# A change to a kernel

A Trainium2 kernel in Tile. Each change is traced through the code before it is run; then its result is given, and at the end why.

## The inputs

From the reference program:

~~~python
D_MODEL = 1024
BATCH = 1
SEQ = 512
DEPTH = 2
GRID_W = 64
CTX_LEN = 256
ROPE_THETA = 10000.0
NORM_EPS = 1e-6
SUBLN_EPS = 1e-5
LN_EPS = 1e-5
Q_BLOCK = 128
A_GROUPS = 8
A_WIDTH = D_MODEL // 2
A_GROUP_DIM = A_WIDTH // A_GROUPS
A_CHUNK = 128
B_HEADS = 4
B_HEAD_DIM = 64
B_V_DIM = 2 * B_HEAD_DIM
B_WIDTH = B_HEADS * B_V_DIM
B_QK = B_HEADS * 2 * B_HEAD_DIM
EVEN_IN = 3 * A_WIDTH + 2 * B_QK + 2 * B_WIDTH
EVEN_MIX = A_WIDTH + B_WIDTH
EVEN_SPLITS = (A_WIDTH, 2 * A_WIDTH, 3 * A_WIDTH, 3 * A_WIDTH + B_QK,
               3 * A_WIDTH + 2 * B_QK, 3 * A_WIDTH + 2 * B_QK + B_WIDTH)
C_HEADS = 8
C_NOPE = 128
C_ROPE = 64
C_V = 128
C_Q_RANK = 256
C_KV_RANK = 128
C_WIDTH = C_HEADS * C_V
ODD_IN = C_Q_RANK + C_KV_RANK + C_ROPE + C_WIDTH
ODD_SPLITS = (C_Q_RANK, C_Q_RANK + C_KV_RANK, C_Q_RANK + C_KV_RANK + C_ROPE)
N_EVEN = (DEPTH + 1) // 2
N_ODD = DEPTH // 2
kernel_name = 'hybrid_gmlp_diffattn_mla_prefix_dit'
F32 = jnp.float32
~~~

The reference program's inputs, by name, type and shape:

~~~text
x: float32 [1, 512, 1024]
c: float32 [1, 1024]
ctx: float32 [1, 256, 1024]
c_ctx: float32 [1024]
norm_w: float32 [2, 1024]
ada_w: float32 [2, 1024, 3072]
ada_b: float32 [2, 3072]
even_w_in: float32 [1, 1024, 3584]
a_ws: float32 [1, 8, 128, 128]
a_bs: float32 [1, 8, 128]
a_ln_w: float32 [1, 512]
a_ln_b: float32 [1, 512]
b_lq1: float32 [1, 64]
b_lk1: float32 [1, 64]
b_lq2: float32 [1, 64]
b_lk2: float32 [1, 64]
b_subln_w: float32 [1, 128]
even_w_out: float32 [1, 1024, 1024]
odd_w_in: float32 [1, 1024, 1472]
c_q_norm_w: float32 [1, 256]
c_wq_b: float32 [1, 256, 1536]
c_kv_norm_w: float32 [1, 128]
c_wkv_b: float32 [1, 128, 2048]
odd_w_out: float32 [1, 1024, 1024]
final_w: float32 [1024]
~~~

## The kernel

This version passes the check below. Parts that the changes do not touch are left out, as marked.

~~~python
import math
from contextlib import ExitStack
import numpy as np
import concourse.bass as bass
import concourse.tile as tile
from concourse import mybir
from concourse.masks import make_identity
from concourse._compat import with_exitstack
F32 = mybir.dt.float32
F32R = mybir.dt.float32r
AF = mybir.ActivationFunctionType
ALU = mybir.AluOpType
AX = mybir.AxisListType
PSUM = bass.MemoryType.PSUM
P = 128
D = 1024
NL = 512
NC_ = 256
# ... lines 19 to 24 stand in the diff
    nc = tc.nc
    PE, ACT, DVE, POOL, SP = nc.tensor, nc.scalar, nc.vector, nc.gpsimd, nc.sync
    cst = ctx.enter_context(tc.tile_pool(name="cst", bufs=1))
    wp = ctx.enter_context(tc.tile_pool(name="wp", bufs=4))
    sp = ctx.enter_context(tc.tile_pool(name="sp", bufs=2))
    ps_mm = ctx.enter_context(tc.tile_pool(name="ps_mm", bufs=2, space=PSUM))
    ps_s = ctx.enter_context(tc.tile_pool(name="ps_s", bufs=2, space=PSUM))
    ps_t = ctx.enter_context(tc.tile_pool(name="ps_t", bufs=2, space=PSUM))
    n_ = [0]
    def nm(s):
        n_[0] += 1
        return f"{s}_{n_[0]}"
    def pool(name, side):
        return tc.alloc_tile_pool(name=name, bufs=1, side=side, reuse_waits="tile")
    def til(pl, shape, dt, tag, bufs=1):
        return pl.tile(shape, dt, tag=tag, name=nm(tag), bufs=bufs)
    def mm_ps():
        return ps_mm.tile([P, 512], F32, tag="mm", name=nm("mm"))
    def tr_ps():
        return ps_t.tile([P, 512], F32, tag="tr", name=nm("tr"))
    def small(n=8):
        return sp.tile([P, n], F32, tag=f"s{n}", name=nm("s"), bufs=12 if n == 8 else 2)
    def split(src, h, l, scale=None, eng=None):
        if scale is None:
            ACT.activation(h, src, AF.Copy)
            (eng or DVE).tensor_tensor(l, src, h.bitcast(F32), op=ALU.subtract)
        else:
            ACT.activation(h, src, AF.Copy, scale=scale)
            DVE.scalar_tensor_tensor(l, src, scale, h.bitcast(F32), op0=ALU.mult, op1=ALU.subtract)
    def mm3(ps, lhs, rhs, first, last):
        (lh, ll), (rh, rl) = lhs, rhs
        PE.matmul(ps, lh, rh, start=first, stop=False)
        PE.matmul(ps, lh, rl, start=False, stop=False)
        PE.matmul(ps, ll, rh, start=False, stop=last)
    def const(name, shape):
        t = cst.tile(shape, F32, name=name + "_sb")
        SP.dma_start(t, a[name])
        return t
    cvec = const("cvec", [P, 8, 2])
    p_xt = pool("xt", "left")
    p_mix = pool("mix", "left")
    p_in = pool("in", "right")
    def load_ada(pl, ch, q, bufs):
# ... lines 68 to 79 stand in the diff
    make_identity(nc, ident)
    ones = cst.tile([P, 1], F32, name="ones")
    DVE.memset(ones, 1.0)
    mhalf = cst.tile([P, 32], F32, name="mhalf")
    DVE.memset(mhalf, -0.5)
    def rsqrt(dst, src, n):
        POOL.tensor_tensor(dst, src, mhalf[:, :n], op=ALU.pow)
    csil = cst.tile([P, 8, 2], F32, name="csil")
    ACT.activation(csil, cvec, AF.Silu)
    AD = cst.tile([P, 2, 6, 4, 2], F32, name="AD")
    gT = cst.tile([P, 2, 8, 2], F32, name="gT")
    def shift_of(li, kt, v):
        return AD[:, li, kt // 2, kt % 2, v:v + 1]
    def ada_acc(acc, w, kts, nv, first):
        for i, kt in enumerate(kts):
            for v in range(nv):
                if first and i == 0:
                    DVE.tensor_scalar(acc[:, v, :], w[:, i, :], csil[:, kt, v:v + 1], None, op0=ALU.mult)
# ... lines 98 to 111 stand in the diff
            DVE.scalar_tensor_tensor(gT[:, li, 2 * j:2 * j + 2, :], AD[:, li, j, 2:4, :], 1.0,
# ... lines 113 to 133 stand in the diff
            for b in range(4):
                PE.transpose(ps[:, b * P:(b + 1) * P], AD[:, li, 4 + j, b, v:v + 1].to_broadcast([P, P]), ident)
            DVE.tensor_copy(g[:, j * 512:(j + 1) * 512], ps)
    def ssq_quarter(xt, acc, j, t0, n):
        for t in range(t0, t0 + n):
            jk = sp.tile([P, 256], F32, tag="junk", name=nm("junk"))
            ACT.activation(jk, xt[:, t, :], AF.Square, accum_out=acc[:, t * 4 + j:t * 4 + j + 1])
    def rstd_of(acc, t0, n):
        s = small(8)
        DVE.tensor_reduce(s[:, :n], acc[:, t0 * 4:(t0 + n) * 4].rearrange("p (t j) -> p t j", j=4), axis=AX.X, op=ALU.add)
        r = small(8)
        DVE.tensor_scalar(s[:, :n], s[:, :n], 1.0 / D, 1e-6, op0=ALU.mult, op1=ALU.add)
        rsqrt(r[:, :n], s[:, :n], n)
        return r
    def rows_of(pl, r, n):
        rb = til(pl, [P, n * P], F32, f"rb{n}")
        ps = tr_ps()
        for t in range(n):
            PE.transpose(ps[:, t * P:(t + 1) * P], r[:, t:t + 1].to_broadcast([P, P]), ident)
        DVE.tensor_copy(rb, ps[:, :n * P])
        return rb
    def modulate(pl, li, xt, j, rb, xh, xl, v):
        t0, n = ((0, 4), (4, 2))[v]
        cols = slice(t0 * P, (t0 + n) * P)
        for i in range(2):
            kt = 2 * j + i
            ps = tr_ps()
            for t in range(n):
                PE.transpose(ps[:, t * P:(t + 1) * P], xt[:, t0 + t, i * P:(i + 1) * P], ident)
            m = til(pl, [P, NL], F32, "xm", 2)[:, :n * P]
            DVE.scalar_tensor_tensor(m, ps[:, :n * P], gT[:, li, kt, v:v + 1], rb, op0=ALU.mult, op1=ALU.mult)
# ... lines 165 to 181 stand in the diff
            for i in range(2):
                t = 2 * p + i
                for kt in range(8):
                    XH, XL = XT[kt // 2]
                    s = (slice(None), kt % 2, slice(t * P, (t + 1) * P))
# ... lines 187 to 194 stand in the diff
            for kt in range(8):
                XH, XL = XT[kt // 2]
                s = (slice(None), kt % 2, slice(t0, t0 + n))
                mm3(ps[:, :n], (h[:, kt, :], l[:, kt, :]), (XH[s], XL[s]), kt == 0, kt == 7)
            res.append(ps[:, :n])
        return res
    SPANS = ((0, NL), (NL, NC_))
    def rope(pl, raw, dst):
        sh = til(pl, [P, NL], F32, "sh")
        DVE.stream_shuffle(sh, raw, ROT)
        POOL.tensor_tensor(dst, raw, cos, op=ALU.mult)
        POOL.tensor_tensor(sh, sh, sin, op=ALU.mult)
        DVE.tensor_tensor(dst, dst, sh, op=ALU.add)
    def half(r0):
        return slice(r0, r0 + 64)
    def stack_q(pl, q, n):
        qs = til(pl, [P, 2, n], F32R, "qs", 2)
        for m in range(2):
            a_, b_ = half(64 * m), half(64 - 64 * m)
            ACT.activation(qs[a_, m, :], q[a_, :n], AF.Copy)
            DVE.tensor_tensor(qs[b_, m, :], q[a_, :n], qs[a_, m, :].bitcast(F32), op=ALU.subtract)
        return qs
    def softmax_exp(S, e, sm, col, K):
        nmx = small(8)
        v = S if K == NT else S[:, :1, :]
        w = 384 if K == NT else 256
        DVE.tensor_reduce(nmx[:, :1], v[:, :, :w], axis=AX.XY, op=ALU.max, negate=True)
        ACT.activation(e.rearrange("p (c k) -> p c k", k=w), v[:, :, :w], AF.Exp, bias=nmx[:, :1],
# ... lines 223 to 228 stand in the diff
        for t in (4, 5):
# ... lines 230 to 238 stand in the diff
        S = ps_s.tile([P, 2, 512], F32, tag="S", name=nm("S"))
        avb += [S[:, c, :] for c in range(2)]
    XT = [tuple(til(p_xt, [P, 2, NT], F32R, f"x{s}{j}") for s in "hl") for j in range(4)]
    for j in range(4):
        xh, xl = XT[j]
        for v in range(2):
# ... lines 245 to 251 stand in the diff
                s = (slice(None), i, slice(t * P, (t + 1) * P))
                mm3(avb[t], (xh[s], xl[s]), (wh[:, i, :], wl[:, i, :]), j == 0 and i == 0, j == 3 and i == 1)
    p_in.release()
    p_a = pool("pa", "right")
    p_ad = pool("ad", "right")
    cos = const("cos", [P, NL])
    sin = const("sin", [P, NL])
    absT = const("absT", [P, 8])
    subw = const("subw", [P, 1])
    lqk = const("lqk", [P, 4, 64])
    lnwb = til(p_a, [P, 2, 512], F32, "lnwb")
    SP.dma_start(lnwb, a["lnwb"])
    DVE.tensor_scalar(subw, subw, 1.0 - LAM_INIT, None, op0=ALU.mult)
    nlam = cst.tile([P, 1], F32, name="nlam")
    lpr = sp.tile([P, 2, 64], F32, tag="junk", name="lpr")
    DVE.tensor_tensor(lpr, lqk[:, 0::2, :], lqk[:, 1::2, :], op=ALU.mult)
    lsum = small(8)
    DVE.tensor_reduce(lsum[:, :2], lpr, axis=AX.X, op=ALU.add)
# ... lines 270 to 278 left out
    for b in range(2):
        def ev(p, ps, b=b):
            ACT.activation(au[b][:, 2 * p:2 * p + 2, :], ps, AF.Gelu)
# ... lines 282 to 284 left out
    for t in range(6):
        st = small(8)
# ... lines 287 to 299 left out
    for g in range(8):
        ps = mm_ps()
# ... lines 302 to 304 left out
        u = au[g // 4][:, :, (g % 4) * 64:(g % 4 + 1) * 64]
        DVE.scalar_tensor_tensor(u, o, absT[:, g:g + 1], u,
                                 op0=ALU.add, op1=ALU.mult)
    for j in range(4):
        ada_later(1, j, 2)
    for j in range(2):
        ada_later(1, 4 + j, 1)
    for b in range(2):
        def ev(p, ps, b=b):
            z = sp.tile([P, 2, 256], F32, tag="z", name=nm("z"))
            ACT.activation(z, ps, AF.Silu)
            POOL.tensor_tensor(au[b][:, 2 * p:2 * p + 2, :], au[b][:, 2 * p:2 * p + 2, :], z, op=ALU.mult)
        proj_tok(XT, load_w256(wch[8 + 2 * b:10 + 2 * b]), range(3), ev)
    p_ad.release()
    p_a.release()
    p_b = pool("pb", "right")
    ob = []
# ... lines 322 to 335 stand in the diff
        KS = til(p_b, [P, 2, NT], F32R, "ks", 2)
        KL = til(p_b, [P, NT], F32R, "kl", 2)
        for m in range(2):
            a_, b_ = half(64 * m), half(64 - 64 * m)
# ... lines 340 to 345 stand in the diff
            es = []
            for i in range(2):
                qt = 2 * pair + i
                e0, e1 = (til(p_b, [P, K], F32, "e", 6) for _ in range(2))
                sm = small(8)
                for m in range(2):
                    S = ps_s.tile([P, 2, 512], F32, tag="S", name=nm("S"))
                    for c, k0, n in s_chunks(K):
                        PE.matmul(S[:, c, :n], QS[:, m, qt * P:(qt + 1) * P], KS[:, m, k0:k0 + n], start=True, stop=False)
# ... lines 355 to 365 stand in the diff
                ps = tr_ps()
                for i in range(2):
                    for q in range(2):
                        PE.transpose(ps[:, i * 256 + q * P:i * 256 + (q + 1) * P],
                                     es[q][:, (2 * j + i) * P:(2 * j + i + 1) * P], ident)
                pv = ps.rearrange("p (i n) -> p i n", i=2)
                ah.append(til(p_b, [P, 2, 256], F32R, "ah", 4))
                al.append(til(p_b, [P, 2, 256], F32R, "al", 4))
                split(pv, ah[j], al[j])
            ps = tr_ps()
            for j, kt in enumerate(kts):
                s = (slice(None), kt, slice((h % 2) * P, (h % 2 + 1) * P))
                mm3(ps[:, :256], (V[0][s], V[1][s]), (ah[j // 2][:, j % 2, :], al[j // 2][:, j % 2, :]), j == 0, j == len(kts) - 1)
            ACT.activation(ob[h // 2][:, h % 2, pair * 256:(pair + 1) * 256], ps[:, :256], AF.Copy)
        o = ob[h // 2][:, h % 2, :]
        sq = til(p_b, [P, NT], F32, "e", 6)
        ACT.activation(sq, o, AF.Square)
        ps = tr_ps()
# ... lines 384 to 391 stand in the diff
                PE.transpose(ps[:, t * P:(t + 1) * P], r[:, t0 + t:t0 + t + 1].to_broadcast([P, P]), ident)
            s = slice(t0 * P, (t0 + n) * P)
            DVE.scalar_tensor_tensor(o[:, s], o[:, s], subw, ps[:, :n * P], op0=ALU.mult, op1=ALU.mult)
    for hp in range(2):
        V = tuple(til(p_b, [P, 6, 256], F32R, "v", 3) for _ in range(2))
        def ev(p, ps, V=V):
            split(ps, V[0][:, 2 * p:2 * p + 2, :], V[1][:, 2 * p:2 * p + 2, :])
        proj_tok(XT, load_w256(wch[12 + 2 * hp:14 + 2 * hp]), range(3), ev)
        ob.append(til(p_mix, [P, 2, NT], F32, "ob", 2))
        for h in (2 * hp, 2 * hp + 1):
            diff_head(h, V)
    p_b.release()
    p_res = pool("res", "right")
    p_mt = pool("mt", "right")
    MT = [None] * 4
    xres = []
    for hp in range(2):
        MT[2 + hp] = tuple(til(p_mt, [P, 2, NT], F32R, "mt", 8) for _ in range(2))
# ... lines 410 to 416 stand in the diff
            split(o, MT[2 + hp][0][:, i, :], MT[2 + hp][1][:, i, :])
    for b in range(2):
        MT[b] = tuple(til(p_mt, [P, 2, NT], F32R, "mt", 8) for _ in range(2))
        for i in range(2):
            for t0, n in ((0, 4), (4, 2)):
                ps = tr_ps()
                for t in range(n):
                    PE.transpose(ps[:, t * P:(t + 1) * P], au[b][:, t0 + t, i * P:(i + 1) * P], ident)
                s = slice(t0 * P, (t0 + n) * P)
                split(ps[:, :n * P], MT[b][0][:, i, s], MT[b][1][:, i, s])
    for j in range(4):
        t = til(p_res, [P, 6, 256], F32, "xr", 4)
        SP.dma_start(t, a["x"][j])
        xres.append(t)
    acc = small(24)
    p_mix.release()
    p_xt.release()
    p_wo = pool("wo", "right")
    gate0 = [til(p_wo, [P, D], F32, "gate", 2) for _ in range(2)]
    for v in range(2):
        gate_rows(gate0[v], 0, v)
    def even_out(j, w, pairs):
        def ev(p, ps):
            y = sp.tile([P, 2, 256], F32, tag="z", name=nm("y"))
            g = gate0[p // 2][:, j * 256:(j + 1) * 256].unsqueeze(1).to_broadcast([P, 2, 256])
            DVE.tensor_tensor(y, ps, g, op=ALU.mult)
            x_ = xres[j][:, 2 * p:2 * p + 2, :]
            POOL.tensor_tensor(x_, x_, y, op=ALU.add)
# ... lines 445 to 460 stand in the diff
    p_n.release()
    p_wo.release()
    p_mt.release()
    p_ol = pool("ol", "right")
# ... lines 465 to 511 stand in the diff
            PE.transpose(ps[:, t * P:(t + 1) * P], ckv[:, t0 + t, :], ident)
# ... lines 513 to 551 stand in the diff
                h = 4 * hq + k
                PE.matmul(ps[:, k * P:(k + 1) * P], wqT[h // 4][:, h % 4, i * P:(i + 1) * P], wkT[:, h, :],
# ... lines 554 to 562 stand in the diff
            s = (slice(None), i, slice(hp * P, (hp + 1) * P))
# ... lines 564 to 581 stand in the diff
            QRs.append(rope_queries(h // 2 + 1))
        if h < 7:
            QNs.append(latent_queries(h + 1))
        QR, QN = QRs[h // 2], QNs[h]
        osp = til(p_c2, [P, 2, NL], F32R, "op", 1)
        for pair in range(2):
            es = []
            for q in range(2):
                qs = slice((2 * pair + q) * P, (2 * pair + q + 1) * P)
                S = ps_s.tile([P, 2, 512], F32, tag="S", name=nm("S"))
                for c, k0, n in s_chunks(NT):
                    ks = slice(k0, k0 + n)
                    o = S[:, c, :n]
                    PE.matmul(o, QR[:, m, qs], KR[0][:, ks], start=True, stop=False)
                    PE.matmul(o, QR[half(64 * m), m, qs], KR[1][half(64 * m), ks], start=False, stop=False)
                    mm3(o, (QN[:, 0, qs], QN[:, 1, qs]), (Kp[0][:, ks], Kp[1][:, ks]), False, True)
                e = til(p_c2, [P, NT], F32, "e", 5)
                sm = small(8)
# ... lines 600 to 605 left out
            for j in range(3):
                ps = tr_ps()
                for i in range(2):
                    for q in range(2):
                        PE.transpose(ps[:, i * 256 + q * P:i * 256 + (q + 1) * P],
                                     es[q][:, (2 * j + i) * P:(2 * j + i + 1) * P], ident)
                pv = ps.rearrange("p (i n) -> p i n", i=2)
                ah.append(til(p_c2, [P, 2, 256], F32R, "ah", 4))
                al.append(til(p_c2, [P, 2, 256], F32R, "al", 4))
                split(pv, ah[j], al[j])
            ps = tr_ps()
            for kt in range(6):
                mm3(ps[:, :256], (Vp[0][:, kt, :], Vp[1][:, kt, :]), (ah[kt // 2][:, kt % 2, :], al[kt // 2][:, kt % 2, :]), kt == 0, kt == 5)
            s = slice(pair * 256, (pair + 1) * 256)
            split(ps[:, :256], osp[:, 0, s], osp[:, 1, s], scale=ckw)
        ps = tr_ps()
        mm3(ps, (wv[0][:, h, :], wv[1][:, h, :]), (osp[:, 0, :], osp[:, 1, :]), True, True)
        y = sp.tile([P, 512], F32, tag="z", name=nm("y"))
# ... lines 624 to 659 stand in the diff
    tok = np.arange(NL)
    ang_r = (tok // 64).astype(np.float32)[:, None] * inv[None, :]
    ang_c = (tok % 64).astype(np.float32)[:, None] * inv[None, :]
    ang = np.concatenate([ang_r, ang_r, ang_c, ang_c], axis=-1)
    sign = np.where((np.arange(64) % 32) < 16, -1.0, 1.0).astype(np.float32)
    cos, sin = np.cos(ang).astype(np.float32), np.sin(ang).astype(np.float32) * sign
    return np.ascontiguousarray(np.tile(cos.T, (2, 1))), np.ascontiguousarray(np.tile(sin.T, (2, 1)))
def _chunks(w, cols, nk):
    K, N = w.shape
    v = w.reshape(K // (P * nk), nk, P, N // cols, cols)
    return v.transpose(3, 0, 2, 1, 4).reshape(-1, P, nk * cols)
def _layout(i):
    A = {k: np.asarray(v) for k, v in i.items()}
    r = {}
    x = np.concatenate([A["x"][0], A["ctx"][0]], 0)
    r["x"] = x.reshape(6, P, 4, 256).transpose(2, 1, 0, 3)
    c = np.stack([A["c"][0], A["c_ctx"]], 0)
# ... lines 677 to 679 left out
    for li in range(2):
# ... lines 681 to 705 left out
    owa = o[:, :448].reshape(8, P, 448).transpose(1, 0, 2)
    r["owa"] = owa.reshape(P, 4, 896).transpose(1, 0, 2)
    r["owz"] = _chunks(o[:, 448:], 128, 8)
    wq = A["c_wq_b"][0].reshape(256, 8, 192)
    r["wqT"] = wq[:, :, :128].transpose(2, 1, 0).reshape(P, 2, 1024).transpose(1, 0, 2)
    r["wqr"] = wq[:, :, 128:].reshape(2, P, 512).transpose(1, 0, 2).reshape(P, 1024)
    wkv = A["c_wkv_b"][0].reshape(128, 8, 256)
    r["wkT"] = wkv[:, :, :128].transpose(2, 1, 0).reshape(P, 1024)
    r["wv"] = wkv[:, :, 128:].reshape(P, 1024)
    r["cqw"] = A["c_q_norm_w"][0].reshape(2, P).T
    r["ckw"] = A["c_kv_norm_w"][0][:, None]
    r["owo"] = _chunks(A["odd_w_out"][0], 256, 4)
    r["finw"] = np.broadcast_to(A["final_w"], (P, D))
    return {k: np.ascontiguousarray(v, dtype=np.float32) for k, v in r.items()}
def kernel(**inputs):
    import concourse.bacc as bacc
    from concourse.bass_utils import run_bass_kernel_spmd
# ... lines 723 to 731 stand in the diff
~~~

## The check

Each version is built for the chip and then run in the instruction-level simulator with its race detector on. The run must end, and the outputs must be finite and agree with the reference within bounds. A version can fail by a data race, a semaphore race, a deadlock, NaN or inf, wrong values, a read of memory that it has not written, or a refusal by the build. The simulator fills memory that was never written with NaN and refuses most reads of bytes that still belong to an earlier tile. Tile gives a tile its slot at its first write; tiles of one tag take their slots in the order in which the code first writes them, while other ready work may be reordered; a deadlock over slots is found when the kernel is built.

## Change 1, to the kernel above

~~~diff
--- before.py
+++ after.py
@@ -19,6 +19,7 @@
 NT = 768
 LAM_INIT = 0.8 - 0.6 * math.exp(-0.3 * 0)
 ROT = [i ^ 16 for i in range(32)]
+KP0, KP1 = 3, 2
 C_SCALE = 192.0 ** -0.5
 @with_exitstack
 def tile_backbone(ctx: ExitStack, tc: tile.TileContext, a: dict, out: bass.AP):
@@ -68,12 +69,12 @@
         w = til(pl, [P, 4, 512], F32, "ada", bufs)
         SP.dma_start(w, a["ada"][ch, q].rearrange("p (k n) -> p k n", k=4))
         return w
+    adaw = [[load_ada(p_in, 0, q, 5) for q in range(2)]]
     xq = []
     for j in range(4):
         t = til(p_in, [P, 6, 256], F32, "x", 4)
         SP.dma_start(t, a["x"][j])
         xq.append(t)
-    adaw = [[load_ada(p_in, 0, q, 6) for q in range(2)]]
     adab = const("adab", [P, 2, 6, 4])
     normw = const("normw", [P, 2, 8])
     ident = cst.tile([P, P], F32, name="ident")
@@ -98,14 +99,21 @@
                 else:
                     DVE.scalar_tensor_tensor(acc[:, v, :], w[:, i, :], csil[:, kt, v:v + 1], acc[:, v, :],
                                              op0=ALU.mult, op1=ALU.add)
-    def ada_finish(li, j, acc, rows, nv):
+    pick = cst.tile([P, 2, 2], F32, name="pick")
+    DVE.memset(pick, 0.0)
+    for v in range(2):
+        DVE.memset(pick[:, v, v:v + 1], 1.0)
+    def ada_finish(pl, li, j, acc, nv, w=None, kts=()):
+        ps = tr_ps()
+        for i, kt in enumerate(kts):
+            PE.matmul(ps[:2, :], csil[:, kt, :], w[:, i, :], start=i == 0, stop=False)
+        for v in range(nv):
+            PE.matmul(ps[:2, :], pick[:, v, :], acc[:, v, :], start=v == 0 and not kts, stop=v == nv - 1)
+        r = til(pl, [2, 512], F32, "adar", 2)
+        ACT.activation(r, ps[:2, :], AF.Copy)
         ps = tr_ps()
         for b in range(4):
-            s = slice(b * P, (b + 1) * P)
-            for v in range(nv):
-                if rows is not None:
-                    PE.matmul(ps[:, 2 * b + v:2 * b + v + 1], rows[:, s], ident[:2, v:v + 1], start=True, stop=False)
-                PE.matmul(ps[:, 2 * b + v:2 * b + v + 1], acc[:, v, s], ones, start=rows is None, stop=True)
+            PE.transpose(ps[:, 2 * b:2 * b + 2], r[:, b * P:(b + 1) * P], ident[:2, :2])
         DVE.tensor_tensor(AD[:, li, j, :, :nv], ps[:, :8].rearrange("p (b v) -> p b v", v=2)[:, :, :nv],
                           adab[:, li, j, :].unsqueeze(2).to_broadcast([P, 4, nv]), op=ALU.add)
         if j < 4:
@@ -113,21 +121,18 @@
                                      normw[:, li, 2 * j:2 * j + 2].unsqueeze(2).to_broadcast([P, 2, 2]),
                                      op0=ALU.add, op1=ALU.mult)
     def ada_start(j, ws):
-        ps = tr_ps()
-        for kt in range(4):
-            PE.matmul(ps[:2, :], csil[:, kt, :], ws[0][:, kt, :], start=kt == 0, stop=kt == 3)
+        kp = KP0 if j == 0 else KP1
         acc = til(p_in, [P, 2, 512], F32, "acc", 2)
-        ada_acc(acc, ws[1], range(4, 8), 2, True)
-        r = til(p_in, [2, 512], F32, "adar", 2)
-        DVE.tensor_copy(r, ps[:2, :])
-        ada_finish(0, j, acc, r, 2)
+        ada_acc(acc, ws[0][:, kp:, :], range(kp, 4), 2, True)
+        ada_acc(acc, ws[1], range(4, 8), 2, False)
+        ada_finish(p_in, 0, j, acc, 2, ws[0], range(kp))
     def ada_later(li, j, nv):
         acc = til(p_ad, [P, 2, 512], F32, "acc")
         for q in range(4):
             w = til(p_ad, [P, 2, 512], F32, "ada", 3)
             SP.dma_start(w, a["ada"][6 * li + j, q // 2].rearrange("p (k n) -> p k n", k=4)[:, 2 * (q % 2):2 * (q % 2) + 2])
             ada_acc(acc, w, (2 * q, 2 * q + 1), nv, q == 0)
-        ada_finish(li, j, acc, None, nv)
+        ada_finish(p_ad, li, j, acc, nv)
     def gate_rows(g, li, v):
         for j in range(2):
             ps = tr_ps()
@@ -165,17 +170,17 @@
             ACT.activation(xh[:, i, cols], m, AF.Identity, bias=shift_of(li, kt, v), scale=1.0)
             DVE.scalar_tensor_tensor(xl[:, i, cols], m, shift_of(li, kt, v), xh[:, i, cols].bitcast(F32),
                                      op0=ALU.add, op1=ALU.subtract)
-    def load_w(src, pl=None, nb=0):
+    def load_w(src, pl=None, nb=0, eng=POOL, tags=("wo", "wo")):
         raw = wp.tile([P, 1024], F32, tag="raw", name=nm("wr"), bufs=2)
         SP.dma_start(raw, src)
         if pl is None:
             h, l = (wp.tile([P, 1024], F32R, tag="w" + s, name=nm("w" + s)) for s in "hl")
         else:
-            h, l = (til(pl, [P, 1024], F32R, "wo", nb) for _ in range(2))
-        split(raw, h, l, eng=POOL)
+            h, l = (til(pl, [P, 1024], F32R, t, nb) for t in tags)
+        split(raw, h, l, eng=eng)
         return h, l
-    def load_w256(srcs, pl=None, nb=0):
-        return [[x.rearrange("p (k n) -> p k n", k=4) for x in load_w(s, pl, nb)] for s in srcs]
+    def load_w256(srcs, pl=None, nb=0, eng=POOL):
+        return [[x.rearrange("p (k n) -> p k n", k=4) for x in load_w(s, pl, nb, eng)] for s in srcs]
     def proj_tok(XT, w, pairs, evac):
         for p in pairs:
             ps = mm_ps().rearrange("p (i n) -> p i n", i=2)
@@ -187,8 +192,8 @@
                     wh, wl = w[kt // 4]
                     mm3(ps[:, i, :], (XH[s], XL[s]), (wh[:, kt % 4, :], wl[:, kt % 4, :]), kt == 0, kt == 7)
             evac(p, ps)
-    def proj_feat(XT, src, spans):
-        h, l = (x.rearrange("p (k n) -> p k n", k=8) for x in load_w(src))
+    def proj_feat(XT, w, spans):
+        h, l = (x.rearrange("p (k n) -> p k n", k=8) for x in w)
         res = []
         for t0, n in spans:
             ps = mm_ps()
@@ -223,6 +228,7 @@
                        scale=1.0, accum_out=sm[:, col:col + 1])
     def s_chunks(K):
         return ((0, 0, 384), (1, 384, 384)) if K == NT else ((0, NL, 256),)
+    ada_start(0, adaw[0])
     acc = small(24)
     for j in range(4):
         ssq_quarter(xq[j], acc, j, 0, 4)
@@ -230,9 +236,7 @@
             jk = til(p_in, [P, 256], F32, "jk")
             DVE.scalar_tensor_tensor(jk, xq[j][:, t, :], 1.0, xq[j][:, t, :], op0=ALU.mult, op1=ALU.mult,
                                      accum_out=acc[:, t * 4 + j:t * 4 + j + 1])
-    ada_start(0, adaw[0])
-    rs = rstd_of(acc, 0, 6)
-    rb = [rows_of(p_in, rs, 4), rows_of(p_in, rs[:, 4:], 2)]
+    rb = [rows_of(p_in, rstd_of(acc, t0, n), n) for t0, n in ((0, 4), (4, 2))]
     wch = a["ew"]
     avb = [mm_ps() for _ in range(2)]
     for _ in range(2):
@@ -245,7 +249,7 @@
             modulate(p_in, 0, xq[j], j, rb[v], xh, xl, v)
         wh, wl = (x.rearrange("p (k n) -> p k n", k=2) for x in load_w(wch[j]))
         if j < 3:
-            adaw.append([load_ada(p_in, j + 1, q, 6) for q in range(2)])
+            adaw.append([load_ada(p_in, j + 1, q, 5) for q in range(2)])
             ada_start(j + 1, adaw[j + 1])
         for t in range(6):
             for i in range(2):
@@ -322,14 +326,14 @@
     def diff_head(h, V):
         qr = til(p_b, [P, NT], F32, "qr", 2)
         raw = til(p_b, [P, NL], F32, "rw")
-        pl, pc = proj_feat(XT, wch[16 + 2 * h], SPANS)
+        pl, pc = proj_feat(XT, load_w(wch[16 + 2 * h]), SPANS)
         ACT.activation(raw, pl, AF.Copy, scale=0.125)
         ACT.activation(qr[:, NL:], pc, AF.Copy, scale=0.125)
         rope(p_b, raw, qr[:, :NL])
         QS = stack_q(p_b, qr, NT)
         kr = til(p_b, [P, NT], F32, "qr", 2)
         raw = til(p_b, [P, NL], F32, "rw")
-        pl, pc = proj_feat(XT, wch[17 + 2 * h], SPANS)
+        pl, pc = proj_feat(XT, load_w(wch[17 + 2 * h]), SPANS)
         ACT.activation(raw, pl, AF.Copy)
         ACT.activation(kr[:, NL:], pc, AF.Copy)
         rope(p_b, raw, kr[:, :NL])
@@ -340,6 +344,7 @@
             ACT.activation(KS[a_, m, :], kr[a_, :], AF.Copy)
             ACT.activation(KS[b_, m, :], kr[a_, :], AF.Copy)
             DVE.tensor_tensor(KL[a_, :], kr[a_, :], KS[a_, m, :].bitcast(F32), op=ALU.subtract)
+        rr = small(8)
         for pair in range(3):
             K = NT if pair < 2 else NC_
             kts = list(range(6)) if pair < 2 else [4, 5]
@@ -355,11 +360,11 @@
                         PE.matmul(S[:, c, :n], QS[half(64 * m), m, qt * P:(qt + 1) * P], KL[half(64 * m), k0:k0 + n],
                                   start=False, stop=True)
                     softmax_exp(S, (e0, e1)[m], sm, m, K)
-                r = small(8)
-                DVE.reciprocal(r[:, :2], sm[:, :2])
-                DVE.tensor_tensor(r[:, 1:2], r[:, 1:2], nlam, op=ALU.mult)
-                DVE.tensor_scalar(e0, e0, r[:, 0:1], None, op0=ALU.mult)
-                DVE.scalar_tensor_tensor(e0, e1, r[:, 1:2], e0, op0=ALU.mult, op1=ALU.add)
+                DVE.reciprocal(rr[:, qt:qt + 1], sm[:, 0:1])
+                w1 = small(8)
+                DVE.reciprocal(w1[:, 0:1], sm[:, 1:2])
+                DVE.scalar_tensor_tensor(w1[:, 1:2], sm[:, 0:1], nlam, w1[:, 0:1], op0=ALU.mult, op1=ALU.mult)
+                DVE.scalar_tensor_tensor(e0, e1, w1[:, 1:2], e0, op0=ALU.mult, op1=ALU.add)
                 es.append(e0)
             ah, al = [], []
             for j in range(len(kts) // 2):
@@ -384,8 +389,12 @@
         for t in range(6):
             PE.matmul(ps[:, t:t + 1], sq[:, t * P:(t + 1) * P], ones, start=True, stop=True)
         r = small(8)
-        DVE.tensor_scalar(r[:, :6], ps[:, :6], 1.0 / 128, 1e-5, op0=ALU.mult, op1=ALU.add)
+        rq = small(8)
+        DVE.tensor_tensor(rq[:, :6], rr[:, :6], rr[:, :6], op=ALU.mult)
+        DVE.scalar_tensor_tensor(r[:, :6], ps[:, :6], 1.0 / 128, rq[:, :6], op0=ALU.mult, op1=ALU.mult)
+        DVE.tensor_scalar(r[:, :6], r[:, :6], 1e-5, None, op0=ALU.add)
         rsqrt(r[:, :6], r[:, :6], 6)
+        DVE.tensor_tensor(r[:, :6], r[:, :6], rr[:, :6], op=ALU.mult)
         for t0, n in ((0, 4), (4, 2)):
             ps = tr_ps()
             for t in range(n):
@@ -410,7 +419,7 @@
         for i in range(2):
             h = 2 * hp + i
             o = ob[hp][:, i, :]
-            for (t0, n), ps in zip(SPANS, proj_feat(XT, wch[24 + h], SPANS)):
+            for (t0, n), ps in zip(SPANS, proj_feat(XT, load_w(wch[24 + h]), SPANS)):
                 z = sp.tile([P, 512], F32, tag="z", name=nm("z"))
                 ACT.activation(z[:, :n], ps, AF.Silu)
                 DVE.tensor_tensor(o[:, t0:t0 + n], o[:, t0:t0 + n], z[:, :n], op=ALU.mult)
@@ -445,16 +454,24 @@
             ssq_quarter(xres[j], acc, j, 2 * p, 2)
         proj_tok(MT, w, pairs, ev)
     for j in range(2):
-        even_out(j, load_w256(a["ewo"][2 * j:2 * j + 2]), range(3))
-    wo = [load_w256(a["ewo"][2 * j:2 * j + 2], p_wo, 8) for j in (2, 3)]
+        even_out(j, load_w256(a["ewo"][2 * j:2 * j + 2], eng=DVE), range(3))
+    wo = [load_w256(a["ewo"][2 * j:2 * j + 2], p_wo, 8, DVE) for j in (2, 3)]
     for j in (2, 3):
         even_out(j, wo[j - 2], range(2))
-    for j in (2, 3):
-        even_out(j, wo[j - 2], range(2, 3))
     p_xt = pool("xt1", "left")
     p_n = pool("n1", "left")
     XT = [tuple(til(p_xt, [P, 2, NT], F32R, f"x{s}{j}") for s in "hl") for j in range(4)]
+    wod = []
+    for c in range(4):
+        raw = wp.tile([P, 2, 448], F32, tag="raw", name=nm("wr"), bufs=2)
+        SP.dma_start(raw, a["owa"][c].rearrange("p (k n) -> p k n", n=448))
+        h, l = (wp.tile([P, 2, 448], F32R, tag="w" + s, name=nm("w" + s)) for s in "hl")
+        split(raw, h, l, eng=POOL)
+        wod.append((h, l))
     for v, (t0, n) in enumerate(((0, 4), (4, 2))):
+        if v == 1:
+            for j in (2, 3):
+                even_out(j, wo[j - 2], range(2, 3))
         rb = rows_of(p_n, rstd_of(acc, t0, n), n)
         for j in range(4):
             modulate(p_n, 1, xres[j], j, rb, *XT[j], v)
@@ -465,47 +482,45 @@
     p_r = pool("r1", "left")
     cqw = const("cqw", [P, 2])
     ckw = const("ckw", [P, 1])
-    wod = []
-    for c in range(4):
-        raw = wp.tile([P, 2, 448], F32, tag="raw", name=nm("wr"), bufs=2)
-        SP.dma_start(raw, a["owa"][c].rearrange("p (k n) -> p k n", n=448))
-        h, l = (til(p_r, [P, 2, 448], F32R, "wod", 8) for _ in range(2))
-        split(raw, h, l)
-        wod.append((h, l))
-    cq = til(p_r, [P, 4, 256], F32, "cq")
-    ckv = til(p_r, [P, 6, P], F32, "ckv")
-    kr = til(p_r, [P, 6, P], F32, "kr")
-    st = small(16)
-    DVE.memset(st, 1.0)
-    for t in range(6):
-        c0 = 0 if t < 4 else 192
-        ps = mm_ps()
+    cr = til(p_r, [P, 6, 448], F32, "cr")
+    krt = til(p_r, [P, NT], F32, "krt")
+    Vp = tuple(til(p_ol, [P, 6, P], F32R, f"vp{s}") for s in "hl")
+    Kp = tuple(til(p_ol, [P, NT], F32R, f"kp{s}") for s in "hl")
+    KR = tuple(til(p_ol, [P, NT], F32R, f"kr{s}") for s in "hl")
+    CQ = [tuple(til(p_ol, [P, NL], F32R, f"cq{s}{i}") for s in "hl") for i in range(2)]
+    def low_rank(t0, n, c0, banks):
         for kt in range(8):
             XH, XL = XT[kt // 2]
-            s = (slice(None), kt % 2, slice(t * P, (t + 1) * P))
             wh, wl = wod[kt // 2]
-            mm3(ps[:, c0:448], (XH[s], XL[s]), (wh[:, kt % 2, c0:], wl[:, kt % 2, c0:]), kt == 0, kt == 7)
-        if t < 4:
-            DVE.tensor_copy(cq[:, t, :], ps[:, :256])
+            for t in range(n):
+                s = (slice(None), kt % 2, slice((t0 + t) * P, (t0 + t + 1) * P))
+                mm3(banks[t][:, c0:448], (XH[s], XL[s]), (wh[:, kt % 2, c0:], wl[:, kt % 2, c0:]), kt == 0, kt == 7)
+        cut = 0 if c0 == 0 else 256
+        cq, ckv, kr = cr[:, :, :256], cr[:, :, 256:384], cr[:, :, 384:448]
+        st = small(8)
+        for t in range(n):
+            DVE.tensor_copy(cr[:, t0 + t, cut:], banks[t][:, cut:448])
             jk = sp.tile([P, 256], F32, tag="junk", name=nm("junk"))
-            ACT.activation(jk, ps[:, :256], AF.Square, accum_out=st[:, t:t + 1])
-        DVE.tensor_copy(ckv[:, t, :], ps[:, 256:384])
-        DVE.tensor_copy(kr[:, t, :].rearrange("p (c n) -> p c n", c=2), ps[:, 384:448].unsqueeze(1).to_broadcast([P, 2, 64]))
-        jk = sp.tile([P, 256], F32, tag="junk", name=nm("junk"))
-        ACT.activation(jk[:, :P], ps[:, 256:384], AF.Square, accum_out=st[:, 4 + t:5 + t])
-    DVE.tensor_scalar(st[:, :4], st[:, :4], 1.0 / 256, 1e-6, op0=ALU.mult, op1=ALU.add)
-    DVE.tensor_scalar(st[:, 4:10], st[:, 4:10], 1.0 / 128, 1e-6, op0=ALU.mult, op1=ALU.add)
-    rsqrt(st, st, 16)
-    DVE.tensor_scalar(st[:, :4], st[:, :4], C_SCALE, None, op0=ALU.mult)
-    for t in range(4):
-        DVE.tensor_scalar(cq[:, t, :], cq[:, t, :], st[:, t:t + 1], None, op0=ALU.mult)
-    for t in range(6):
-        DVE.tensor_scalar(ckv[:, t, :], ckv[:, t, :], st[:, 4 + t:5 + t], None, op0=ALU.mult)
-    Vp = tuple(til(p_ol, [P, 6, P], F32R, f"vp{s}") for s in "hl")
-    split(ckv, Vp[0], Vp[1])
-    Kp = tuple(til(p_ol, [P, NT], F32R, f"kp{s}") for s in "hl")
-    krt = til(p_r, [P, NT], F32, "krt")
-    for t0, n in ((0, 4), (4, 2)):
+            ACT.activation(jk[:, :P], ckv[:, t0 + t, :], AF.Square, accum_out=st[:, t:t + 1])
+            if c0 == 0:
+                jk = sp.tile([P, 256], F32, tag="junk", name=nm("junk"))
+                ACT.activation(jk, cq[:, t, :], AF.Square, accum_out=st[:, n + t:n + t + 1])
+        m = 2 * n if c0 == 0 else n
+        DVE.tensor_scalar(st[:, :n], st[:, :n], 1.0 / 128, 1e-6, op0=ALU.mult, op1=ALU.add)
+        if c0 == 0:
+            DVE.tensor_scalar(st[:, n:m], st[:, n:m], 1.0 / 256, 1e-6, op0=ALU.mult, op1=ALU.add)
+        rsqrt(st[:, :m], st[:, :m], m)
+        for t in range(n):
+            DVE.tensor_scalar(ckv[:, t0 + t, :], ckv[:, t0 + t, :], st[:, t:t + 1], None, op0=ALU.mult)
+        if c0 == 0:
+            for t in range(n):
+                DVE.tensor_scalar(cq[:, t, :], cq[:, t, :], st[:, n + t:n + t + 1], C_SCALE, op0=ALU.mult, op1=ALU.mult)
+            for i in range(2):
+                ps = tr_ps()
+                for t in range(4):
+                    PE.transpose(ps[:, t * P:(t + 1) * P], cq[:, t, i * P:(i + 1) * P], ident)
+                split(ps, CQ[i][0], CQ[i][1], scale=cqw[:, i:i + 1])
+        split(ckv[:, t0:t0 + n, :], Vp[0][:, t0:t0 + n, :], Vp[1][:, t0:t0 + n, :])
         s = slice(t0 * P, (t0 + n) * P)
         ps = tr_ps()
         for t in range(n):
@@ -513,39 +528,33 @@
         split(ps[:, :n * P], Kp[0][:, s], Kp[1][:, s], scale=ckw)
         ps = tr_ps()
         for t in range(n):
-            PE.transpose(ps[:, t * P:(t + 1) * P], kr[:, t0 + t, :], ident)
-        ACT.activation(krt[:, s], ps[:, :n * P], AF.Copy)
-    krr = til(p_r, [P, NT], F32, "krr")
-    rope(p_r, krt[:, :NL], krr[:, :NL])
-    DVE.tensor_copy(krr[:, NL:], krt[:, NL:])
-    KR = tuple(til(p_ol, [P, NT], F32R, f"kr{s}") for s in "hl")
-    split(krr, KR[0], KR[1])
-    CQ = []
-    for i in range(2):
-        ps = tr_ps()
-        for t in range(4):
-            PE.transpose(ps[:, t * P:(t + 1) * P], cq[:, t, i * P:(i + 1) * P], ident)
-        CQ.append(tuple(til(p_ol, [P, NL], F32R, f"cq{s}{i}") for s in "hl"))
-        split(ps, CQ[i][0], CQ[i][1], scale=cqw[:, i:i + 1])
+            PE.transpose(ps[:64, t * P:(t + 1) * P], kr[:, t0 + t, :], ident)
+        ACT.activation(krt[:64, s], ps[:64, :n * P], AF.Copy)
+        DVE.tensor_copy(krt[64:, s], ps[:64, :n * P])
+        if c0 == 0:
+            krr = til(p_r, [P, NL], F32, "krr")
+            rope(p_r, krt[:, s], krr)
+            split(krr, KR[0][:, s], KR[1][:, s])
+        else:
+            split(krt[:, s], KR[0][:, s], KR[1][:, s])
+    S = [ps_s.tile([P, 2, 512], F32, tag="S", name=nm("S")) for _ in range(2)]
+    low_rank(0, 4, 0, [s_[:, c, :] for s_ in S for c in range(2)])
+    low_rank(4, 2, 192, [mm_ps(), mm_ps()])
     zT = [til(p_ol, [P, 2, NL], F32, "zT", 4) for _ in range(4)]
-    for h in range(8):
-        (ps,) = proj_feat(XT, a["owz"][h], SPANS[:1])
-        ACT.activation(zT[h // 2][:, h % 2, :], ps, AF.Silu)
-    wv = tuple(x.rearrange("p (h n) -> p h n", h=8) for x in load_w(a["wv"]))
-    wqr = tuple(x.rearrange("p (k n) -> p k n", k=2) for x in load_w(a["wqr"]))
-    p_r.release()
-    p_xt.release()
-    p_mc = pool("mc", "left")
-    p_c = pool("pc", "left")
-    p_w = pool("pw", "left")
-    wqT = [til(p_w, [P, 4, 256], F32, "wqT", 2) for _ in range(2)]
+    def head_gates(hs):
+        for h in hs:
+            w = load_w(a["owz"][h], p_ol, 2, eng=DVE, tags=(("qs", "qs"), ("qn", "qn"))[h]) if h < 2 else load_w(a["owz"][h], eng=DVE)
+            (ps,) = proj_feat(XT, w, SPANS[:1])
+            ACT.activation(zT[h // 2][:, h % 2, :], ps, AF.Silu)
+    head_gates(range(2))
+    wqT = [til(p_ol, [P, 4, 256], F32, "wqt", 3) for _ in range(2)]
     for i in range(2):
         SP.dma_start(wqT[i], a["wqT"][i].rearrange("p (h n) -> p h n", h=4))
-    wkT = til(p_w, [P, 8, P], F32, "wkT")
+    wkT = til(p_ol, [P, 8, P], F32, "wqt", 3)
     SP.dma_start(wkT, a["wkT"].rearrange("p (h n) -> p h n", h=8))
     WQ = []
     for i in range(2):
-        WQ.append(tuple(til(p_c, [P, 8, P], F32R, f"wqk{s}{i}") for s in "hl"))
+        WQ.append(tuple(til(p_ol, [P, 8, P], F32R, f"wqk{s}{i}") for s in "hl"))
         for hq in range(2):
             ps = mm_ps()
             for k in range(4):
@@ -554,9 +563,10 @@
                           start=True, stop=True)
             pv = ps.rearrange("p (k n) -> p k n", k=4)
             split(pv, WQ[i][0][:, 4 * hq:4 * hq + 4, :], WQ[i][1][:, 4 * hq:4 * hq + 4, :])
-    p_w.release()
-    p_c2 = pool("pc2", "left")
-    MC = [tuple(til(p_mc, [P, 2, NL], F32R, "mc", 8) for _ in range(2)) for _ in range(4)]
+    p_r.release()
+    head_gates(range(2, 6))
+    wv = tuple(x.rearrange("p (h n) -> p h n", h=8) for x in load_w(a["wv"], eng=DVE))
+    wqr = tuple(x.rearrange("p (k n) -> p k n", k=2) for x in load_w(a["wqr"], eng=DVE))
     def rope_queries(hp):
         ps = mm_ps()
         for i in range(2):
@@ -564,18 +574,23 @@
             mm3(ps, (wqr[0][s], wqr[1][s]), CQ[i], i == 0, i == 1)
         raw = til(sp, [P, NL], F32, "z", 2)
         ACT.activation(raw, ps, AF.Copy)
-        qrt = til(p_c2, [P, NL], F32, "qr")
-        rope(p_c2, raw, qrt)
-        return stack_q(p_c2, qrt, NL)
+        qrt = til(p_ol, [P, NL], F32, "qr")
+        rope(p_ol, raw, qrt)
+        return stack_q(p_ol, qrt, NL)
     def latent_queries(h):
         ps = mm_ps()
         for i in range(2):
             mm3(ps, (WQ[i][0][:, h, :], WQ[i][1][:, h, :]), CQ[i], i == 0, i == 1)
-        QN = til(p_c2, [P, 2, NL], F32R, "qn", 2)
+        QN = til(p_ol, [P, 2, NL], F32R, "qn", 2)
         split(ps, QN[:, 0, :], QN[:, 1, :])
         return QN
     QRs = [rope_queries(0)]
     QNs = [latent_queries(0)]
+    head_gates((6, 7))
+    p_xt.release()
+    p_mc = pool("mc", "left")
+    p_c2 = pool("pc2", "left")
+    MC = [tuple(til(p_mc, [P, 2, NL], F32R, "mc", 8) for _ in range(2)) for _ in range(4)]
     for h in range(8):
         m = h % 2
         if m == 0 and h < 6:
@@ -624,36 +639,41 @@
         DVE.tensor_tensor(y, ps, zT[h // 2][:, h % 2, :], op=ALU.mult)
         split(y, MC[h // 2][0][:, h % 2, :NL], MC[h // 2][1][:, h % 2, :NL])
     p_c2.release()
-    p_c.release()
-    p_wo = pool("wo1", "left")
+    p_ol.release()
+    p_wo = pool("wo1", "right")
     gate1, finw = (til(p_wo, [P, D], F32, "gate", 2) for _ in range(2))
     gate_rows(gate1, 1, 0)
     SP.dma_start(finw, a["finw"])
     acc = small(24)
-    def odd_out(j, w, pairs):
-        def ev(p, ps):
-            y = sp.tile([P, 2, 256], F32, tag="z", name=nm("y"))
-            g = gate1[:, j * 256:(j + 1) * 256].unsqueeze(1).to_broadcast([P, 2, 256])
-            DVE.tensor_tensor(y, ps, g, op=ALU.mult)
-            x_ = xres[j][:, 2 * p:2 * p + 2, :]
+    yt = [til(p_wo, [P, D], F32, "yt", 4) for _ in range(4)]
+    def odd_out(j, w, ts):
+        c = slice(j * 256, (j + 1) * 256)
+        for t in ts:
+            ps = mm_ps()[:, :256]
+            for h in range(8):
+                MH, ML = MC[h // 2]
+                s = (slice(None), h % 2, slice(t * P, (t + 1) * P))
+                wh, wl = w[h // 4]
+                mm3(ps, (MH[s], ML[s]), (wh[:, h % 4, :], wl[:, h % 4, :]), h == 0, h == 7)
+            x_ = xres[j][:, t, :]
+            y = sp.tile([P, 256], F32, tag="z", name=nm("y"))
+            DVE.tensor_tensor(y, ps, gate1[:, c], op=ALU.mult)
             DVE.tensor_tensor(x_, x_, y, op=ALU.add)
-            ssq_quarter(xres[j], acc, j, 2 * p, 2)
-        proj_tok(MC, w, pairs, ev)
-    odd_out(0, load_w256(a["owo"][0:2]), range(2))
-    wo = [load_w256(a["owo"][2 * j:2 * j + 2], p_wo, 12) for j in range(1, 4)]
-    for p in range(2):
-        for j in range(1, 4):
-            odd_out(j, wo[j - 1], (p,))
-        rs = rstd_of(acc, 2 * p, 2)
-        for j in range(4):
-            for i in range(2):
-                x_ = xres[j][:, 2 * p + i, :]
-                DVE.scalar_tensor_tensor(x_, x_, rs[:, i:i + 1], finw[:, j * 256:(j + 1) * 256],
-                                         op0=ALU.mult, op1=ALU.mult)
-            SP.dma_start(out[j].rearrange("p (t n) -> p t n", t=4)[:, 2 * p:2 * p + 2, :], xres[j][:, 2 * p:2 * p + 2, :])
+            jk = sp.tile([P, 256], F32, tag="junk", name=nm("junk"))
+            ACT.activation(jk, x_, AF.Square, accum_out=acc[:, t * 4 + j:t * 4 + j + 1])
+            (POOL if j < 2 else DVE).tensor_tensor(yt[t][:, c], x_, finw[:, c], op=ALU.mult)
+    odd_out(0, load_w256(a["owo"][0:2]), range(4))
+    wo = [load_w256(a["owo"][2 * j:2 * j + 2], p_wo, 12, DVE) for j in range(1, 4)]
+    odd_out(1, wo[0], range(4))
+    for t in range(4):
+        for j in (2, 3):
+            odd_out(j, wo[j - 1], (t,))
+        rs = rstd_of(acc, t, 1)
+        DVE.tensor_scalar(yt[t][:, :640], yt[t][:, :640], rs[:, :1], None, op0=ALU.mult)
+        ACT.activation(yt[t][:, 640:], yt[t][:, 640:], AF.Copy, scale=rs[:, :1])
+        SP.dma_start(out[t * P:(t + 1) * P, :], yt[t])
     p_wo.release()
     p_mc.release()
-    p_ol.release()
     p_res.release()
 def _rope_tables():
     inv = np.float32(10000.0) ** (-np.arange(0, 32, 2, dtype=np.float32) / np.float32(32))
@@ -723,9 +743,8 @@
     arrays = _layout(inputs)
     nc = bacc.Bacc("TRN2", target_bir_lowering=False, num_devices=1, dynamic_dma_scratch_size=1024)
     aps = {k: nc.dram_tensor("in_" + k, v.shape, F32, kind="ExternalInput").ap() for k, v in arrays.items()}
-    out = nc.dram_tensor("out_dram", (4, P, 1024), F32, kind="ExternalOutput").ap()
+    out = nc.dram_tensor("out_dram", (NL, D), F32, kind="ExternalOutput").ap()
     with tile.TileContext(nc) as tc:
         tile_backbone(tc, aps, out)
     r = run_bass_kernel_spmd(nc, [{"in_" + k: v for k, v in arrays.items()}], core_ids=[0])
-    o = np.asarray(r.results[0]["out_dram"]).reshape(4, P, 4, 256)
-    return np.ascontiguousarray(o.transpose(2, 1, 0, 3).reshape(1, NL, D))
+    return np.asarray(r.results[0]["out_dram"]).reshape(1, NL, D)
~~~

### Trace

1. The hunks, in diff order.
 - `KP0, KP1 = 3, 2`: constants only.
 - `adaw` loads move ahead of `xq`; tag "ada" in `p_in` goes from 6 slots to 5.
 - `ada_finish`: new constant `pick`, one PSUM tile for `ps[:2, :]`, "adar" in the caller's pool, then four transposes. `ada_start` and `ada_later` follow it.
 - `load_w` gains `eng` and `tags`; `proj_feat` takes loaded weights.
 - `ada_start(0, ...)` moves earlier; `rstd_of` is called per span.
 - `diff_head`: new `rr`, `w1`, `rq` in tag "s8"; softmax normalisation is deferred.
 - Layer 1: `wod` moves into `wp` tags "wh"/"wl"; `even_out` for the last pair moves into the `v == 1` trip.
 - `low_rank` replaces the per-token loop; `cr`, `krt`, `krr` are in `p_r`; banks come from `ps_s`, then `ps_mm`.
 - `head_gates`: "qs"/"qn" slots in `p_ol` hold weights. `wqT`, `wkT`, `WQ`, "qr", "sh", "qs", "qn" move into `p_ol`; `p_c` and `p_w` vanish.
 - The tail: `p_ol` is released earlier, `p_wo` sits on the right, `yt` is added, and the output has a row layout.

2. `ada_finish` values. For j = 0, kp is 3: matmuls cover kt 0 to 2 with `start=i == 0`. `ada_acc(acc, ws[0][:, kp:, :], range(kp, 4), 2, True)` covers kt 3, and the second call covers 4 to 7. For j = 1 the split is 0–1, 2–3, 4–7. Each kt enters once. `pick[:, 0, :]` is columns (1, 0), so its matmul adds the partition sum of `acc[:, 0, :]` to row 0 and zero to row 1; v = 1 is symmetric. With `nv` = 1 only `acc[:, 0, :]` is read, so the unwritten half stays unread. With empty `kts`, v = 0 carries the start. The accumulation group is contiguous in one bank, as the Trainium skill's PSUM page wants: the first matmul clears the written-bits and the rest add. The transposes take `r[:, b * P:(b + 1) * P]`, [2, 128], to [128, 2] with `ident[:2, :2]`. Shapes agree.

3. Does `rr` block its own tag? `rr` is first written at qt 0 and last read after qt 5. Each qt takes `sm`, two `nmx` and `w1`, so about 24 "s8" tiles follow it with 12 slots. If slots were strictly cyclic, the twelfth successor would wait on `rr`, whose last reader waits on that successor. Slots are taken from a free pool, so `rr` occupies one and eleven circulate. That suspicion closes on the allocation rule.

4. Is the deferred normalisation right? With e0, e1 unnormalised and sums s0, s1, the new e0 is e0 + e1·(s0·nlam/s1). Scaled by 1/s0 it is the old value. The mean square is multiplied by `rq` = rr², 1e-5 is added, the power is taken, and the result is multiplied by `rr`: the same normalised row. `rr` has columns 0 to 5 all written before `rr[:, :6]` is read. This holds.

5. `wod` in `wp`: tags "wh" and "wl" have four slots each, and four chunks fill them. Between their writes and `low_rank(4, 2, ...)` the code has no default `load_w`, since `even_out` uses `wo` from `p_wo`. No slot cycle appears. A chunk needs 2·448 = 896 words, under 1024.

6. `low_rank(0, 4, 0, ...)` uses the four halves of two "S" tiles, one 2 KiB bank each, so four accumulation groups open together in distinct banks. `low_rank(4, 2, 192, ...)` uses the two "mm" banks and columns 192 to 447; only columns 256 on are copied by `cut`. `st` has 8 columns; n = 4 with `m` = 8 fills them. `krt[64:, s]` is written by VectorE from PSUM partitions 0–63, a single-input copy. The rows read are written.

7. Pool order. Left: `p_xt`, `p_r`; `p_r` is released first, then `p_xt`, then `p_mc`, `p_c2` are opened. Right: `p_res`, `p_ol`, then `p_wo`. The stacks nest. The remaining matter is size, because `p_ol` now lives from before `low_rank` to after the head loop.

8. Size of `p_ol`, in KiB per partition:
 - `vp`, `kp`, `kr`: 2·3 each, 18.
 - `cq`: four of 2, 8.
 - `zT`: four of [2, 512], 16.
 - "qs" 2·4 = 8 and "qn" 2·4 = 8.
 - `til(p_ol, [P, 4, 256], F32, "wqt", 3)`: 3·4 = 12.
 - `wqk`: four of [8, 128], 16.
 - "qr" 2 and "sh" 2 from `rope(p_ol, ...)`.
 The sum is 90.

9. The whole of SBUF in the head loop:
 - `p_res`: four of [6, 256], 24.
 - `p_ol`: 90.
 - `p_mc`: "mc" 8·4 = 32.
 - `p_c2`: "op" 4, "e" 5·3 = 15, "ah" 4·2 = 8, "al" 8, together 35.
 - `wp`: "raw" 2·4, "wh" 4·4, "wl" 4·4, 40.
 - `cst`: `cos` and `sin` 4, `lqk` 1, `ident` 0.5, the rest about 1.5, near 7.
 - `sp`: "z" 2·2, "junk" 2·1, the small tags about 0.6, near 6.6.
 The total is near 234.6. The Trainium skill's SBUF page gives 224 KiB of active memory per partition, less the descriptor scratch. The excess is over 10 KiB.

10. Is the count itself sound against the old kernel? There the head loop held `p_res` 24, `p_ol` 42, `p_mc` 32, `p_c` 16, `p_c2` 55 (with "qs", "qn", "qr", "sh"), `wp` 40, `cst` and `sp` about 13.6: 222.6. That fits under 224, with the scratch set by `dynamic_dma_scratch_size=1024` at about 1 KiB. The old `p_w.release()` returned the 12 KiB of `wqT` and `wkT` before `p_c2` opened. In the new code they are in `p_ol`, which is released only after `p_c2.release()`. The difference is exactly those 12 KiB.

11. Could lazy placement of tags rescue it? At the head loop every `p_ol` tag has already been written, "wqt" included, and nothing printed reuses that tag later. Earlier, before `p_r.release()`, the state is also too large even without "qr" and "sh": 24 + 86 + 48 (`xt1`) + 17.5 (`cr` 10.5, `krt` 3, `krr` 2, "sh" 2) + 40 + 13.6, about 229. Both moments exceed 224.

12. The tail, briefly. `p_wo` holds gate 8, `yt` 16 and "wo" 48, after `p_ol` and `p_c2` are gone: small. Output rows `out[t * P:(t + 1) * P, :]` match `yt[t]`, [128, 1024].

13. Weighing: the values, slots and banks that were traced hold together. The per-partition space does not, and this is met while the kernel is built, before any instruction runs. The remaining doubt is the hidden allocator's treatment of dead tags within a live pool. The forecast is a refusal for lack of SBUF space.

Verdict before the run: the build refuses it (chance of passing: 13 in 100).

### Result

The version was refused by the build.

~~~text
ValueError: Not enough space for pool "r1" with 17.5 kb per partition, max_allocated=0 in MemoryType.SB. There was 7.5625 kb per partition left
  Pool allocated at kernel.py:39
  line 748, in kernel: tile_backbone(tc, aps, out)
~~~

## Trying a fix

Steps 8 to 11 found this. "r1" is `p_r`: 17.5 wanted, 7.5625 left, so 9.9375 KiB short, with `p_ol` charged its full 90. The 12 KiB of "wqt" are the excess, and they would overfill the head loop too. They need a pool released after `WQ`.

~~~diff
--- before.py
+++ after.py
@@ -548,8 +548,10 @@
             ACT.activation(zT[h // 2][:, h % 2, :], ps, AF.Silu)
     head_gates(range(2))
-    wqT = [til(p_ol, [P, 4, 256], F32, "wqt", 3) for _ in range(2)]
+    p_r.release()
+    p_w = pool("pw", "left")
+    wqT = [til(p_w, [P, 4, 256], F32, "wqt", 3) for _ in range(2)]
     for i in range(2):
         SP.dma_start(wqT[i], a["wqT"][i].rearrange("p (h n) -> p h n", h=4))
-    wkT = til(p_ol, [P, 8, P], F32, "wqt", 3)
+    wkT = til(p_w, [P, 8, P], F32, "wqt", 3)
     SP.dma_start(wkT, a["wkT"].rearrange("p (h n) -> p h n", h=8))
     WQ = []
@@ -564,5 +566,5 @@
             pv = ps.rearrange("p (k n) -> p k n", k=4)
             split(pv, WQ[i][0][:, 4 * hq:4 * hq + 4, :], WQ[i][1][:, 4 * hq:4 * hq + 4, :])
-    p_r.release()
+    p_w.release()
     head_gates(range(2, 6))
     wv = tuple(x.rearrange("p (h n) -> p h n", h=8) for x in load_w(a["wv"], eng=DVE))
~~~

With `p_ol` at 78, "r1" finds 19.5625 KiB for its 17.5. `p_w` takes 12 after "r1" is gone, above `p_xt`, so the left stack nests. In the head loop 24 + 78 + 32 + 35 = 169 meets the 169.5625 that the message implies, a margin of only 0.5625. The `WQ` weights now wait for tiles of "r1", whose readers do not depend on them. A slot deadlock or wrong value hidden until now is the remaining risk. Chance of passing: 85 in 100.

The patched version passed the check.

The run confirms that both openings now fit, "r1" and the head loop, and that the later hunks pass together with the patch; on a chip it was not run. The patch cures the fault for the check. It gives up some overlap: loads of `wqT` and `wkT` into addresses of "r1" wait for the last use of those tiles.

## Why change 1 failed

The rule comes from the message together with the code: a pool needs room for all its tags beside every pool still open, those of its tags that are first written later included. "qr" and "sh" of `p_ol` therefore counted before their first write. Before the change, `wqT` and `wkT` stood in `p_w`, opened only after `p_r` and `p_xt` had been released, so they never counted beside either.

On a chip. The build refuses this version, so no program exists and nothing reaches a chip.

The trace in hindsight. Steps 8 and 11 decided it: the 90 KiB of `p_ol`, then the sum with "r1" open. Step 9 put the excess at the head loop, and step 11 added the moment before `p_r.release()`; the message names the latter, which comes first. The 229 of step 11 left out "qr" and "sh"; the message's remainder fits the full 90, with about 13.4 for `cst` and `sp` below a limit near 223. Step 13's doubt was over dead tags, but when "r1" opens no tag of `p_ol` is dead yet, so that doubt did not decide. The head loop's overflow was never reached by a run; in the patched version the total there is near 222.4, and it fits. Step 3 rested on the rule that slots come from a free pool, and the patched version, which keeps `rr`, agrees with it.

To carry over. When short-lived tiles move into a pool that outlives them, add up that pool's tags in full, later ones included, together with all the pools that are open beside it, at each opening of a pool during its life. Here the head loop was not the only such opening that overflowed: "r1" did too.
